# A change to a kernel

A Trainium2 kernel in raw Bass. Each change is traced through the code before it is run; then its result is given, and at the end why.

## The inputs

From the reference program:

~~~python
D_MODEL = 1024
BATCH = 1
SEQ = 1024
DEPTH = 1
EPS = 1e-6
D_CONV = D_MODEL // 2
CONV_K = 3
HEAD_DIM = 64
N_HEADS = (D_MODEL // 2) // HEAD_DIM
N_KV_HEADS = 2
GQA_GROUP = N_HEADS // N_KV_HEADS
D_ATTN = N_HEADS * HEAD_DIM
D_KV = N_KV_HEADS * HEAD_DIM
WINDOW = 128
BLK = 128
D_MIX = D_CONV + D_ATTN
D_IN_PROJ = 3 * D_CONV + D_ATTN + 2 * D_KV
N_EXPERTS = 64
TOP_K = 8
N_GROUPS = 8
TOPK_GROUPS = 4
D_EXPERT = D_MODEL // 4
ROUTED_SCALE = 2.5
MOE_BLK = 128
kernel_name = "hymba_conv_swa_sink_alibi_moe_block"
_drawn_inputs = setup_inputs
def setup_inputs(seed: int = 0) -> dict:
    key = jax.random.key(seed)
    ks = jax.random.split(key, 20)
    f32 = jnp.float32
    nrm = lambda k, shape, scale: jax.random.normal(k, shape, f32) * scale
    gain = lambda k, shape: 1.0 + 0.02 * jax.random.normal(k, shape, f32)
    L = DEPTH
    return {
        "x": jax.random.normal(ks[0], (BATCH, SEQ, D_MODEL), f32),
        "mix_norm_w": gain(ks[1], (L, D_MODEL)),
        "w_in": nrm(ks[2], (L, D_MODEL, D_IN_PROJ), D_MODEL ** -0.5),
        "conv_w": nrm(ks[3], (L, CONV_K, D_CONV), CONV_K ** -0.5),
        "q_norm_w": gain(ks[4], (L, HEAD_DIM)),
        "k_norm_w": gain(ks[5], (L, HEAD_DIM)),
        "sinks": nrm(ks[6], (L, N_HEADS), 0.5),
        "conv_out_norm_w": gain(ks[7], (L, D_CONV)),
        "attn_out_norm_w": gain(ks[8], (L, D_ATTN)),
        "w_out": nrm(ks[9], (L, D_MIX, D_MODEL), D_MIX ** -0.5),
        "ffn_norm_w": gain(ks[10], (L, D_MODEL)),
        "w_router": nrm(ks[11], (L, D_MODEL, N_EXPERTS), D_MODEL ** -0.5),
        "router_bias": nrm(ks[12], (L, N_EXPERTS), 0.01),
        "w_exp_gate": nrm(ks[13], (L, N_EXPERTS, D_MODEL, D_EXPERT), D_MODEL ** -0.5),
        "w_exp_up": nrm(ks[14], (L, N_EXPERTS, D_MODEL, D_EXPERT), D_MODEL ** -0.5),
        "w_exp_down": nrm(ks[15], (L, N_EXPERTS, D_EXPERT, D_MODEL), D_EXPERT ** -0.5),
        "w_sh_gate": nrm(ks[16], (L, D_MODEL, D_EXPERT), D_MODEL ** -0.5),
        "w_sh_up": nrm(ks[17], (L, D_MODEL, D_EXPERT), D_MODEL ** -0.5),
        "w_sh_down": nrm(ks[18], (L, D_EXPERT, D_MODEL), D_EXPERT ** -0.5),
    }
def setup_inputs(seed=0):
    import zlib
    import numpy as np
    out = dict(_drawn_inputs(seed))
    spreads = {}
    factors = {}
    for name, (base, spread) in spreads.items():
        noise = np.random.default_rng([zlib.crc32(name.encode()), seed]).standard_normal(out[name].shape)
        drawn = base * np.exp(spread * noise) if base else spread * noise
        out[name] = __import__('jax').numpy.asarray(drawn.astype(out[name].dtype))
    for name, factor in factors.items():
        out[name] = (out[name] * factor).astype(out[name].dtype)
    return out
~~~

## The kernel

This version passes the check below. Parts that the changes do not touch are left out, as marked.

~~~python
from contextlib import ExitStack
import concourse.bass as bass
from concourse import mybir
F32 = mybir.dt.float32
BF16 = mybir.dt.bfloat16
I32 = mybir.dt.int32
ALU = mybir.AluOpType
ACT = mybir.ActivationFunctionType
AX = mybir.AxisListType
P = 128
EPS = 1e-6
BIG = 1e30
# ... lines 13 to 20 left out
def hymba_moe(nc, x, mix_norm_w, w_in, conv_w, q_norm_w, k_norm_w, sinks, conv_out_norm_w, attn_out_norm_w,
              w_out, ffn_norm_w, w_router, router_bias, w_exp_gate, w_exp_up, w_exp_down, w_sh_gate, w_sh_up,
              w_sh_down, out):
    S, D = x.shape[1], x.shape[2]
# ... lines 25 to 32 left out
    NE = w_router.shape[2]
    FE = w_exp_gate.shape[3]
    NG, TOPG, TOPK = 8, 4, 8
    EG = NE // NG
    NT = S // P
# ... lines 38 to 40 left out
    JMAX = S * TOPK // P + NE
    JT = JMAX + 6
    MIN_TRIPS = S * TOPK // P // 2
# ... lines 44 to 48 left out
    with ExitStack() as ctx:
        def sb(name, shape, dt=F32):
            return ctx.enter_context(nc.sbuf_tensor(name, shape, dt))
        def sem(name):
            return ctx.enter_context(nc.semaphore(name))
# ... lines 54 to 103 left out
        dist_i = setup[:, 0:2 * P].bitcast(I32)
# ... lines 105 to 107 left out
        iota_ji = setup[0:NE, 8 * P:8 * P + JT].bitcast(I32)
        job0 = setup[:, 10 * P:10 * P + 2 * JT].rearrange("p (j c) -> p j c", c=2)
        job_i = setup[:, 13 * P:13 * P + JT].bitcast(I32).rearrange("p (j a) -> p j a", a=1)
# ... lines 111 to 124 left out
        mb = sb("mb", [P, NE])
        mr = sb("mr", [P, NE])
        g8 = sb("g8", [P, NG, 8])
        gs = sb("gs", [P, NG])
        gcmp = sb("gcmp", [P, NG, NG])
        geq = sb("geq", [P, NG, NG])
        rank = sb("rank", [P, NG])
        top = sb("top", [P, 8])
        wsum = sb("wsum", [P, 2])
        w_all = sb("w_all", [P, NT, NE])
        m_all = sb("m_all", [P, NT, NE], BF16)
        msum = sb("msum", [P, NT + 1, NE], BF16)
        pos = sb("pos", [P, NT, NE])
        at[0] = 0
        xg = cut(2 * D).rearrange("p (b n) -> p b n", b=2)
        ysb = cut(2 * D).rearrange("p (b n) -> p b n", b=2)
        x1l = cut(2 * D).rearrange("p (b n) -> p b n", b=2)
        xT = cut(D).rearrange("p (k n) -> p k n", k=KT)
        sg = cut(FE)
        hh = cut(FE)
        hT = cut(FE).rearrange("p (f n) -> p f n", f=FT)
        posi = cut(NT * NE).bitcast(I32)
        chunk = cut(NT * NE)
        within = cut(NT * NE)
        addr = cut(NT * NE).rearrange("p (t e) -> p t e", t=NT)
        eq = cut(8 * NE).rearrange("p (j e) -> p j e", j=8)
        base = cut(2 * NE)
        nbf = cut(NE)
        tab = cut(2 * JT).rearrange("p (j c) -> p j c", c=2)
        cnt_i = sb("cnt_i", [NE, 2], I32)
        nb_bf = sb("nb_bf", [NE, 1], BF16)
        nb_row = sb("nb_row", [NE, P], BF16)
        jend_col = sb("jend_col", [NE, 1])
# ... lines 158 to 164 stand in the diff
        tok_i = sb("tok_i", [P, NT, 8], I32)
        gidx = sb("gidx", [P, 2], I32)
        sidx = sb("sidx", [P, 2], I32)
        s_const_ld = sem("const_ld")
        s_mixw_ld = sem("mixw_ld")
        s_const_pool = sem("const_pool")
        s_const_dve = sem("const_dve")
        s_wout_ld = sem("wout_ld")
        s_init_st = sem("init_st")
        s_u_st = sem("u_st")
        s_u_ld = sem("u_ld")
        s_xn_st = sem("xn_st")
        s_x1_st = sem("x1_st")
        s_x_rms = sem("x_rms")
        s_x_scaled = sem("x_scaled")
        s_uT_ready = sem("uT_ready")
        s_tx = sem("tx")
        s_txn = sem("txn")
        s_tqk = sem("tqk")
        s_ty = sem("ty")
        s_scores = sem("scores")
        s_pt = sem("pt")
        s_pv = sem("pv")
        s_proj = sem("proj")
        s_proj_out = sem("proj_out")
        s_logits = sem("logits")
        s_position = sem("position")
        s_outproj = sem("outproj")
        s_qk_norm = sem("qk_norm")
        s_qkT = sem("qkT")
        s_soft = sem("soft")
        s_exps = sem("exps")
        s_pT_ready = sem("pT_ready")
        s_o_norm = sem("o_norm")
        s_y_sq = sem("y_sq")
        s_y_rms = sem("y_rms")
        s_y_scaled = sem("y_scaled")
        s_yT_ready = sem("yT_ready")
        s_u_ready = sem("u_ready")
        s_conv = sem("conv")
        s_x1_ready = sem("x1_ready")
        s_x1_sq = sem("x1_sq")
        s_xn_ready = sem("xn_ready")
        s_xnT_ready = sem("xnT_ready")
        s_sigm = sem("sigm")
        s_route = sem("route")
        s_pos_ready = sem("pos_ready")
# ... lines 212 to 217 stand in the diff
        s_gu = sem("gu")
        s_silu = sem("silu")
        s_h_ready = sem("h_ready")
        s_th = sem("th")
        s_hT_ready = sem("hT_ready")
        s_down = sem("down")
        s_y_ready = sem("y_ready")
        s_xT_ready = sem("xT_ready")
        s_idx_cp = sem("idx_cp")
        s_added = sem("added")
        s_x_sq = sem("x_sq")
        x_ld = [sem(f"x_ld{b}") for b in range(2)]
        g_ld = [sem(f"g_ld{b}") for b in range(2)]
        r_ld = [sem(f"r_ld{b}") for b in range(2)]
        sh_st = [sem(f"sh_st{b}") for b in range(2)]
        sh_x1 = [sem(f"sh_x1{b}") for b in range(2)]
        win_ld = [sem(f"win_ld_{g}") for g in ("c", "h", "b", "q", "kv")]
        w_ld = [sem(f"w_ld{b}") for b in range(NSLOT)]
        carried = {e.engine: sem(f"carried_{n}") for n, e in
                   (("sp", nc.sync), ("pool", nc.gpsimd), ("dve", nc.vector))}
        N_CONST = 11
        GROUPS = [("c", DC, DC), ("h", 2 * DC, DC), ("b", 0, DC), ("q", 3 * DC, DA), ("kv", 3 * DC + DA, 2 * DKV)]
        NGR = len(GROUPS)
        N_RT = NG + 17
        def first_job_pairs(eng, body, last_first):
            body(0, 0, True)
            with eng.Fori(0, (NSH - 2) // 2) as i:
                body(2 * i + 1, 1, False)
                body(2 * i + 2, 0, False)
            body(NSH - 1, 1, False)
        def front(eng, step):
            step(Tile(0, 0, 0), True, False)
            with eng.Fori(0, (NT - 2) // 2) as i:
# ... lines 251 to 256 stand in the diff
            return ap.to_broadcast(shape)
        block = ctx.enter_context(nc.Block())
        @block.sync
        def _(sp):
            def load_x(T):
                sp.dma_start(x_sb[:, T.par], x2[bass.ds(T.t * P, P), :]).then_inc(x_ld[T.par], 16)
            load_x(Tile(0, 0, 0))
            for g, (_, c0, n) in enumerate(GROUPS):
                sp.dma_start(w_in_sb[:, :, c0:c0 + n], w_in[0].rearrange("(k p) n -> p k n", p=P)[:, :, c0:c0 + n]) \
                  .then_inc(win_ld[g], 16)
                if g == 2:
                    sp.wait_ge(s_const_pool, 15)
            load_x(Tile(1, 1, 0))
            sp.dma_start(w_out_sb, w_out[0].rearrange("(k p) n -> p k n", p=P)).then_inc(s_wout_ld, 16)
            sp.wait_ge(s_const_dve, 6)
            sp.dma_start(table.rearrange("(p j) c -> p j c", p=P), job0[:, :, :]).then_inc(s_init_st, 16)
            sp.dma_start(u_dram[0:2, :], zrow[:, :]).then_inc(s_init_st, 16)
            sp.wait_ge(s_init_st, 32)
            def shift_u(T):
                sp.wait_ge(s_u_ready, T.t + 1)
                sp.dma_start(u_dram[bass.ds(T.t * P + 2, P), :], u_sb).then_inc(s_u_st, 16)
                sp.wait_ge(s_u_st, (T.t + 1) * 16)
                carry(sp)
                sp.wait_ge(s_conv, T.t * 6)
                sp.dma_start(u1, u_dram[bass.ds(T.t * P + 1, P), :]).then_inc(s_u_ld, 16)
                sp.dma_start(u2, u_dram[bass.ds(T.t * P, P), :]).then_inc(s_u_ld, 16)
            def step(T, first, last):
                if not last:
                    shift_u(T.next())
            shift_u(Tile(0, 0, 0))
            def step_x(T, first, last):
                step(T, first, last)
            step_x(Tile(0, 0, 0), True, False)
            sp.wait_ge(s_x1_ready, 1)
            load_x(Tile(2, 0, 1))
            with sp.Fori(0, (NT - 2) // 2 - 1) as i:
# ... lines 293 to 308 left out
            load_w(0, w_sh_gate[0], w_sh_up[0], w_sh_down[0])
            load_w(1, w_exp_gate[0, 0], w_exp_up[0, 0], w_exp_down[0, 0])
            load_w(2, w_exp_gate[0, 1], w_exp_up[0, 1], w_exp_down[0, 1])
            sp.wait_ge(s_outproj, NT)
            load_w(3, w_exp_gate[0, 2], w_exp_up[0, 2], w_exp_down[0, 2])
            sp.wait_ge(s_xn_st, 16 * NT)
            sp.wait_ge(s_x1_st, 16 * NT)
            sp.wait_ge(s_txn, NT)
            sp.wait_ge(s_pv, NT)
            sp.wait_ge(s_route, NT * N_RT)
            def shared_rows(j, par):
                sp.dma_start(xg[:, par], xn_dram[bass.ds(j * P, P), :]).then_inc(r_ld[par], 16)
            def shared_x1(j, par):
                sp.dma_start(x1l[:, par], x1_dram[bass.ds(j * P, P), :]).then_inc(sh_x1[par], 16)
            shared_rows(0, 0)
            shared_rows(1, 1)
            shared_x1(0, 0)
            shared_x1(1, 1)
            def shared_out(j, par):
                sp.wait_ge(s_y_ready, j + 1)
                sp.dma_start(out2[bass.ds(j * P, P), :], ysb[:, par]).then_inc(sh_st[par], 16)
            for j in range(NSH):
                if j + 2 < NSH:
                    sp.wait_ge(s_xg_t, j + 1)
                    shared_rows(j + 2, j % 2)
                if j >= 1:
                    if 1 < j + 1 < NSH:
                        sp.wait_ge(s_y_ready, j)
                        shared_x1(j + 1, (j + 1) % 2)
                    shared_out(j - 1, (j - 1) % 2)
            shared_out(NSH - 1, (NSH - 1) % 2)
            def load_e(e, slot):
                load_w(slot, w_exp_gate[0, bass.ds(e, 1)].rearrange("a k f -> (a k) f"),
                       w_exp_up[0, bass.ds(e, 1)].rearrange("a k f -> (a k) f"),
# ... lines 343 to 349 stand in the diff
                    ended_at = sp.value_load(jend_i[0:1, bass.ds(e - NSLOT, 1)], min_val=0, max_val=JMAX)
                    sp.wait_ge(s_down, ended_at + NSH)
                    load_e(e, (k + 1) % NSLOT)
            n_trips = sp.value_load(trips_i[0:1, 0:1], min_val=MIN_TRIPS, max_val=JMAX // 2 + 1)
            sp.wait_ge(s_added, n_trips * 32 + 16)
            carry(sp)
        @block.gpsimd
        def _(pool):
            def const(dst, src):
                pool.dma_start(dst, src, allow_slow_non_contiguous=True).then_inc(s_const_ld, 16)
            pool.dma_start(mixw[:, :], mix_norm_w[0].rearrange("(k p) -> p k", p=P),
                           allow_slow_non_contiguous=True).then_inc(s_mixw_ld, 16)
            nc.gpsimd.memset(minus_half[:, :], -0.5).then_inc(s_const_pool, 1)
            nc.gpsimd.memset(ident[:, :], 0.0).then_inc(s_const_pool, 1)
            pool.wait_ge(s_const_pool, 2)
            nc.gpsimd.affine_select(out=ident[:, :], in_=ident[:, :], compare_op=ALU.not_equal, fill=1.0, base=0,
                                    pattern=[[-1, P]], channel_multiplier=1).then_inc(s_const_pool, 1)
            def rsqrt(out_, in_, n, sem_, before):
                pool.wait_ge(sem_, before)
                nc.gpsimd.tensor_tensor(out_, in_, minus_half[:, 0:n], ALU.pow).then_inc(sem_, 1)
            def rsqrt_x(T):
                rsqrt(st_x[:, 2:3], st_x[:, 1:2], 1, s_x_rms, T.t * 2 + 1)
            rsqrt_x(Tile(0, 0, 0))
            const(outw[:, 0:KT // 2], conv_out_norm_w[0].rearrange("(k p) -> p k", p=P))
            const(outw[:, KT // 2:KT], attn_out_norm_w[0].rearrange("(k p) -> p k", p=P))
            for h in range(NKV):
                const(qw[h * HD:(h + 1) * HD, :], q_norm_w[0].rearrange("(p a) -> p a", a=1))
                const(kw[h * HD:(h + 1) * HD, :], k_norm_w[0].rearrange("(p a) -> p a", a=1))
            const(sink[:, :], sinks[0].partition_broadcast(P))
            const(convw[:, :, :].rearrange("p k n -> p (k n)"), conv_w[0].rearrange("k n -> (k n)").partition_broadcast(P))
            const(ffnw[:, :], ffn_norm_w[0].partition_broadcast(P))
            const(rbias[:, :], router_bias[0].partition_broadcast(P))
            const(wr[:, :, :].rearrange("p k n -> p (k n)"), w_router[0].rearrange("(p k) n -> p (k n)", k=KT))
            nc.gpsimd.memset(ones_bf[:, :], 1.0).then_inc(s_const_pool, 1)
# ... lines 384 to 427 left out
            for t in range(NT):
                pool.wait_ge(s_post_idx, 6 * (t + 1))
                for j in range(8):
                    n = t * 8 + j
                    pool.indirect_dma_start(out=table[:, :],
                                            out_offset=bass.IndirectOffsetOnAxis(ap=slot_i[:, n:n + 1], axis=0),
                                            in_=pay[:, t, j, :], in_offset=None).then_inc(s_sc_tab, 16)
            pool.wait_ge(s_sc_tab, 16 * NT * 8)
            pool.dma_start(tab[:, :, :], table.rearrange("(p j) c -> p j c", p=P)).then_inc(s_added, 16)
            tab_i = tab[:, :, :].bitcast(I32)
            def gather(j, par, copies):
                pool.wait_ge(s_xg_t, j - 1)
                nc.gpsimd.tensor_copy(gidx[:, par:par + 1], tab_i[:, bass.ds(j - NSH, 1), 0:1]
                                      .rearrange("p a b -> p (a b)")).then_inc(s_idx_cp, 1)
                pool.wait_ge(s_idx_cp, copies + 1)
                carry(pool)
                pool.indirect_dma_start(out=xg[:, par], out_offset=None, in_=xn_dram[:, :],
                                        in_offset=bass.IndirectOffsetOnAxis(ap=gidx[:, par:par + 1], axis=0),
                                        bounds_check=S - 1, oob_is_err=False).then_inc(g_ld[par], 16)
            def scatter(j, par, copies):
                nc.gpsimd.tensor_copy(sidx[:, par:par + 1], tab_i[:, bass.ds(j - NSH, 1), 0:1]
                                      .rearrange("p a b -> p (a b)")).then_inc(s_idx_cp, 1)
                pool.wait_ge(s_idx_cp, copies + 1)
                pool.wait_ge(s_y_ready, j + 1)
                pool.wait_ge(s_added, (j - (NSH - 1)) * 16)
                carry(pool)
                pool.indirect_dma_start(out=out2[:, :],
                                        out_offset=bass.IndirectOffsetOnAxis(ap=sidx[:, par:par + 1], axis=0),
                                        in_=ysb[:, par], in_offset=None, bounds_check=S - 1,
                                        oob_is_err=False, compute_op=ALU.add).then_inc(s_added, 16)
            pool.wait_ge(s_added, 16)
            gather(NSH, 0, 0)
            gather(NSH + 1, 1, 1)
# ... lines 461 to 473 stand in the diff
        @block.tensor
        def _(pe):
            def mm(out_, lhsT, rhs, start, stop):
                return nc.tensor.matmul(out_, lhsT, rhs, start=start, stop=stop)
            def t_x(T):
                pe.wait_ge(s_x_scaled, T.t + 1)
                for k in range(KT):
                    i = nc.tensor.transpose(psT[:, k, :], xs[:, k * P:(k + 1) * P], ident[:, :])
                i.then_inc(s_tx, 1)
            def project(T, g):
                _, c0, n = GROUPS[g]
                bank = (NGR * T.par + g) % 2
                if g == 0:
                    pe.wait_ge(s_uT_ready, T.t + 1)
                if not (isinstance(T.t, int) and T.t == 0 and g < 2):
                    pe.wait_ge(s_proj_out, T.t * NGR + (g - 1))
                for k in range(KT):
                    i = mm(psP[:, bank, 0:n], uT[:, k, :], w_in_sb[:, k, c0:c0 + n], k == 0, k == KT - 1)
                i.then_inc(s_proj, 1)
            def t_qk(T):
                pe.wait_ge(s_qk_norm, (T.t + 1) * 8)
                for hp in range(HP):
                    nc.tensor.transpose(psT[:, hp, :], qn[:, hp * P:(hp + 1) * P], ident[:, :])
                nc.tensor.transpose(psT[:, HP, :], kn[:, :], ident[:, :]).then_inc(s_tqk, 1)
            def scores(T, first):
                pe.wait_ge(s_qkT, (T.t + 1) * 2)
                if not first:
                    pe.wait_ge(s_x1_ready, T.t)
                for kv in range(NKV):
                    r = slice(kv * HD, (kv + 1) * HD)
                    for hp in range(HP):
                        h = kv * HP + hp
                        o = psW[:, h // 2, (h % 2) * 2 * P:(h % 2 + 1) * 2 * P]
# ... lines 507 to 605 left out
            pe.wait_ge(s_post, 4)
# ... lines 607 to 609 left out
            pe.wait_ge(s_post, 6)
# ... lines 611 to 623 left out
                for k in range(KT):
                    if isinstance(w0, int):
                        w = wts[:, w0:w0 + 2 * GUW]
                    else:
                        w = wts[:, bass.ds(w0, 2 * GUW)]
                    rhs = w.rearrange("p (m k f) -> p m k f", m=2, k=KT)[:, :, k, :]
                    i = mm(psP[:, par, :].rearrange("p (m f) -> p m f", m=2), xT[:, k, :], rhs, k == 0, k == KT - 1)
                i.then_inc(s_gu, 1)
            def t_h(j):
                pe.wait_ge(s_h_ready, j + 1)
                for f in range(FT):
                    i = nc.tensor.transpose(psW[:, 0, f * P:(f + 1) * P], hh[:, f * P:(f + 1) * P], ident[:, :])
                i.then_inc(s_th, 1)
            def down(j, w0):
                pe.wait_ge(s_hT_ready, j + 1)
                if not (isinstance(j, int) and j == 0):
                    pe.wait_ge(s_y_ready, j)
                for n in range(2):
                    for f in range(FT):
                        o = 2 * GUW + f * D + n * 512
                        rhs = wts[:, w0 + o:w0 + o + 512] if isinstance(w0, int) else wts[:, bass.ds(w0 + o, 512)]
                        i = mm(psW[:, 2 + n, :], hT[:, f, :], rhs, f == 0, f == FT - 1)
                i.then_inc(s_down, 1)
            pe.wait_ge(w_ld[0], 48)
            t_job(0, 0, r_ld, 1)
            for j in range(NSH):
                gate_up(j, j % 2, 0)
                if j + 1 < NSH:
                    t_job(j + 1, (j + 1) % 2, r_ld, (j + 1) // 2 + 1)
                else:
                    t_job(NSH, 0, g_ld, 1)
                if j >= 1:
                    down(j - 1, 0)
# ... lines 657 to 665 stand in the diff
                    now = pe.value_load(ring_i[0:1, bass.ds(r + 1, 1)], min_val=1, max_val=NE)
                    for sl in range(NSLOT):
                        loads = (now + (NSLOT - sl)) // NSLOT
                        pe.wait_ge(w_ld[sl], (loads + (1 >> loads)) * 48)
                    gate_up(r + NSH, k, (now % NSLOT) * SLOTW)
# ... lines 671 to 676 stand in the diff
        def _(act):
            A = nc.scalar.activation
            def x_square(T):
                act.wait_ge(x_ld[T.par], (T.half + 1) * 16)
                A(junk[:, :], x_sb[:, T.par], ACT.Square, accum_out=st_x[:, 0:1]).then_inc(s_x_sq, 1)
            def x_scale(T):
                act.wait_ge(s_x_rms, (T.t + 1) * 2)
                if not isinstance(T.t, int) or T.t >= 1:
                    act.wait_ge(s_tx, T.t)
                A(xs, x_sb[:, T.par], ACT.Copy, scale=st_x[:, 2:3]).then_inc(s_x_scaled, 1)
            def read_group(T, g):
                name, _, n = GROUPS[g]
                bank = (NGR * T.par + g) % 2
                dst = {"c": c_sb, "h": h_sb, "b": b_sb, "q": q_sb}.get(name)
                if name == "kv":
                    dst = kv_sb[:, T.par, :]
                zero = isinstance(T.t, int) and T.t == 0
                if not zero:
                    if name == "c":
                        act.wait_ge(s_conv, T.t * 6)
                        act.wait_ge(s_u_st, T.t * 16)
                    if name == "h":
                        act.wait_ge(s_u_ready, T.t)
                    if name == "b":
                        act.wait_ge(s_conv, T.t * 6)
                    if name in "qkv":
                        act.wait_ge(s_qk_norm, T.t * 8)
                    if name == "kv":
                        act.wait_ge(s_pv, T.t)
                act.wait_ge(s_proj, T.t * NGR + g + 1)
                A(dst, psP[:, bank, 0:n], ACT.Copy).then_inc(s_proj_out, 1)
            def read_qk(T, first):
                act.wait_ge(s_tqk, T.t + 1)
# ... lines 710 to 778 left out
                    read_group(N, 3)
                    read_group(N, 4)
                    read_qk(N, False)
                x1_square(T)
            T0 = Tile(0, 0, 0)
            x_square(T0)
            x_scale(T0)
            for g in range(NGR):
                read_group(T0, g)
            act.wait_ge(s_const_ld, 16 * N_CONST)
            read_qk(T0, True)
            front(act, step)
            TL = Tile(NT - 1, 1, NT // 2 - 1)
            read_xn(TL)
            sigmoid(TL)
            def silu(j, par):
                act.wait_ge(s_gu, j + 1)
                if not (isinstance(j, int) and j == 0):
                    act.wait_ge(s_h_ready, j)
                A(sg, psP[:, par, 0:FE], ACT.Silu).then_inc(s_silu, 1)
            def read_h(j):
                act.wait_ge(s_th, j + 1)
                if not (isinstance(j, int) and j == 0):
                    act.wait_ge(s_down, j)
                A(hT.rearrange("p f n -> p (f n)"), psW[:, 0, 0:FE], ACT.Copy).then_inc(s_hT_ready, 1)
            def read_y(j, par, static):
                act.wait_ge(s_down, j + 1)
                if static:
                    act.wait_ge(sh_st[0], 8 * NSH)
                    act.wait_ge(sh_st[1], 8 * NSH)
                else:
                    act.wait_ge(s_added, (j - NSH) * 16)
                A(ysb[:, par], psW[:, 2:4, :].rearrange("p a n -> p (a n)"), ACT.Copy).then_inc(s_y_ready, 1)
            act.wait_ge(s_y_sq, 2 * NT)
# ... lines 813 to 831 stand in the diff
            V = nc.vector
            def mean_eps(tmp, src, n, sem_):
                V.tensor_scalar(tmp, src, 1.0 / n, EPS, ALU.mult, ALU.add).then_inc(sem_, 1)
            def constants():
                dve.wait_ge(s_const_pool, 15)
                V.memset(one_col[:, :], 1.0).then_inc(s_const_dve, 1)
                V.memset(zrow[:, :], 0.0).then_inc(s_const_dve, 1)
                V.memset(msum[:, 0, :], 0.0).then_inc(s_const_dve, 1)
                V.memset(job0[:, :, :], 0.0).then_inc(s_const_dve, 1)
                V.tensor_copy(iota_j[:, :], iota_ji).then_inc(s_const_dve, 1)
                dve.wait_ge(s_const_dve, 5)
                V.tensor_copy(job0[:, :, 0:1].bitcast(I32), job_i[:, :, :]).then_inc(s_const_dve, 1)
                V.tensor_copy(pay[:, :, :, 0:1].bitcast(I32).rearrange("p t j a -> p t (j a)"), tok_i[:, :, :]) \
                 .then_inc(s_const_dve, 1)
                V.tensor_copy(dist, dist_i).then_inc(s_const_dve, 1)
                dve.wait_ge(s_const_dve, 8)
                V.tensor_scalar(far, dist, 0.0, -BIG, ALU.is_lt, ALU.mult).then_inc(s_const_dve, 1)
                V.tensor_scalar(far_b, dist, float(P), -BIG, ALU.is_ge, ALU.mult).then_inc(s_const_dve, 1)
                dve.wait_ge(s_const_dve, 10)
                V.tensor_tensor(far, far, far_b, ALU.add).then_inc(s_const_dve, 1)
                dve.wait_ge(s_const_dve, 11)
                for h in range(NH):
                    V.scalar_tensor_tensor(out=bias[:, h, :], in0=dist, scalar=-(2.0 ** (-8.0 * (h + 1) / NH)),
                                           in1=far, op0=ALU.mult, op1=ALU.add).then_inc(s_const_dve, 1)
                dve.wait_ge(s_const_dve, 11 + NH)
                dve.wait_ge(s_const_ld, 16 * N_CONST)
            def x_rms(T):
                dve.wait_ge(s_x_sq, T.t + 1)
                mean_eps(st_x[:, 1:2], st_x[:, 0:1], D, s_x_rms)
            def read_uT(T):
                dve.wait_ge(s_tx, T.t + 1)
                if not (isinstance(T.t, int) and T.t == 0):
                    dve.wait_ge(s_proj, T.t * NGR)
                V.tensor_tensor(uT, psT[:, :, :], bc(mixw[:, :].unsqueeze(2), [P, KT, P]), ALU.mult) \
                 .then_inc(s_uT_ready, 1)
            def u_mul(T):
                dve.wait_ge(s_proj_out, T.t * NGR + 2)
                V.tensor_tensor(u_sb, c_sb, h_sb, ALU.mult).then_inc(s_u_ready, 1)
            def conv(T):
# ... lines 871 to 874 left out
                V.tensor_tensor(u2, u2, convw[:, 0, :], ALU.mult).then_inc(s_conv, 1)
                V.tensor_tensor(u1, u1, convw[:, 1, :], ALU.mult).then_inc(s_conv, 1)
                dve.wait_ge(s_conv, b + 2)
                V.tensor_tensor(u2, u2, u1, ALU.add).then_inc(s_conv, 1)
                dve.wait_ge(s_conv, b + 3)
                V.tensor_tensor(u1, u_sb, convw[:, 2, :], ALU.mult).then_inc(s_conv, 1)
                dve.wait_ge(s_conv, b + 4)
                V.tensor_tensor(u2, u2, u1, ALU.add).then_inc(s_conv, 1)
# ... lines 883 to 885 left out
                V.tensor_tensor(y_conv, u2, b_sb, ALU.mult).then_inc(s_conv, 1)
            def qk_norm(T):
# ... lines 888 to 892 left out
                V.tensor_tensor(dsq[:, :], q_sb, q_sb, ALU.mult).then_inc(s_qk_norm, 1)
                dve.wait_ge(s_qk_norm, b + 1)
                V.tensor_reduce(st_q[:, 0, 0:NH], dsq[:, :].rearrange("p (h d) -> p h d", h=NH), AX.X, ALU.add) \
                 .then_inc(s_qk_norm, 1)
                dve.wait_ge(s_qk_norm, b + 2)
                V.tensor_tensor(dsq[:, 0:DKV], k, k, ALU.mult).then_inc(s_qk_norm, 1)
                dve.wait_ge(s_qk_norm, b + 3)
                V.tensor_reduce(st_q[:, 0, NH:NH + NKV], dsq[:, 0:DKV].rearrange("p (h d) -> p h d", h=NKV), AX.X,
                                ALU.add).then_inc(s_qk_norm, 1)
# ... lines 902 to 904 left out
                V.tensor_tensor(qn.rearrange("p (h v d) -> p v h d", h=HP, v=NKV),
                                q_sb.rearrange("p (v h d) -> p v h d", h=HP, v=NKV),
                                bc(st_q[:, 2, 0:NH].rearrange("p (v h) -> p v h", v=NKV).unsqueeze(3),
                                   [P, NKV, HP, HD]), ALU.mult).then_inc(s_qk_norm, 1)
                V.tensor_tensor(kn[:, :].rearrange("p (h d) -> p h d", h=NKV), k.rearrange("p (h d) -> p h d", h=NKV),
                                bc(st_q[:, 2, NH:NH + NKV].unsqueeze(2), [P, NKV, HD]), ALU.mult) \
                 .then_inc(s_qk_norm, 1)
            def soft_a(T, first):
# ... lines 913 to 916 left out
                V.scalar_tensor_tensor(out=s_sb[:, :, a:2 * P],
                                       in0=psW[:, :, :].rearrange("p b (c k) -> p (b c) k", c=2)[:, :, a:2 * P],
                                       scalar=float(HD) ** -0.5, in1=bias[:, :, a:2 * P], op0=ALU.mult,
                                       op1=ALU.add).then_inc(s_soft, 1)
            def soft_b(T, first):
# ... lines 922 to 928 left out
                V.tensor_scalar(st_s[:, 2, :], st_s[:, 1, :], -1.0, None, ALU.mult).then_inc(s_soft, 1)
                V.tensor_tensor(st_s[:, 3, :], sink[:, :], st_s[:, 1, :], ALU.subtract).then_inc(s_soft, 1)
            def o_norm(T):
                b = T.t * 3
                dve.wait_ge(s_exps, (T.t + 1) * 9)
                V.tensor_tensor(st_s[:, 6, :], st_s[:, 4, :], st_s[:, 5, :], ALU.add).then_inc(s_o_norm, 1)
# ... lines 935 to 940 left out
                V.tensor_tensor(y_attn.rearrange("p (h d) -> p h d", h=NH),
                                psW[:, 0, :].rearrange("p (h d) -> p h d", h=NH),
                                bc(st_s[:, 7, :].unsqueeze(2), [P, NH, HD]), ALU.mult).then_inc(s_o_norm, 1)
# ... lines 944 to 946 left out
            def read_yT(T):
# ... lines 948 to 950 left out
                V.tensor_tensor(yT, psT[:, :, :], bc(outw[:, :].unsqueeze(2), [P, KT, P]), ALU.mult) \
                 .then_inc(s_yT_ready, 1)
            def x1_add(T):
                dve.wait_ge(s_outproj, T.t + 1)
                V.tensor_tensor(x1, psW[:, 2:4, :].rearrange("p a n -> p (a n)"), x_sb[:, T.par], ALU.add) \
                 .then_inc(s_x1_ready, 1)
            def xn_make(T):
# ... lines 958 to 961 left out
                V.scalar_tensor_tensor(out=xn.rearrange("t (k p) -> t p k", k=KT),
                                       in0=x1.rearrange("t (p k) -> t p k", k=KT), scalar=st_n[:, 2:3],
                                       in1=ffnw[:, :].rearrange("t (p k) -> t p k", k=KT), op0=ALU.mult,
                                       op1=ALU.mult).then_inc(s_xn_ready, 1)
            def route(T):
# ... lines 967 to 974 left out
                done(V.tensor_tensor(bi[:, :], sc[:, :], rbias[:, :], ALU.add))
# ... lines 976 to 978 left out
                done(V.tensor_tensor(gs[:, :], g8[:, :, 0], g8[:, :, 1], ALU.add))
# ... lines 980 to 983 left out
                done(V.tensor_tensor(geq[:, :, :], geq[:, :, :], gtri[:, :, :], ALU.mult))
                done(V.tensor_tensor(gcmp[:, :, :], gcmp[:, :, :], geq[:, :, :], ALU.add))
                done(V.tensor_reduce(rank[:, :], gcmp[:, :, :], AX.X, ALU.add))
                done(V.tensor_scalar(rank[:, :], rank[:, :], TOPG - 0.5, -BIG, ALU.is_gt, ALU.mult))
                done(V.tensor_tensor(mb[:, :].rearrange("p (g e) -> p g e", g=NG),
                                     bi[:, :].rearrange("p (g e) -> p g e", g=NG),
                                     bc(rank[:, :].unsqueeze(2), [P, NG, EG]), ALU.add))
# ... lines 991 to 997 left out
                done(V.tensor_tensor(msum[:, bass.ds(T.t + 1, 1), :].rearrange("p a e -> p (a e)"), m,
                                     msum[:, bass.ds(T.t, 1), :].rearrange("p a e -> p (a e)"), ALU.add), False)
                done(V.tensor_tensor(mb[:, :], sc[:, :], m, ALU.mult))
                done(V.tensor_reduce(wsum[:, 0:1], mb[:, :], AX.X, ALU.add))
                done(V.reciprocal(wsum[:, 1:2], wsum[:, 0:1]))
                V.tensor_scalar(w, mb[:, :], wsum[:, 1:2], SCALE_ROUTED, ALU.mult, ALU.mult).then_inc(s_route, 1)
# ... lines 1004 to 1035 left out
            read_uT(T0)
            constants()
            u_mul(T0)
            qk_norm(T0)
            conv(T0)
            front(dve, step)
            TL = Tile(NT - 1, 1, NT // 2 - 1)
            xn_make(TL)
            route(TL)
            read_pos(TL)
            dve.wait_ge(s_pre_pe, 1)
            V.tensor_scalar(cnt_i[:, 0:1], psW[0:NE, 1, 0:1], float(P - 1), None, ALU.add).then_inc(s_post, 1)
            dve.wait_ge(s_post, 1)
            V.tensor_scalar(cnt_i[:, 1:2], cnt_i[:, 0:1], 7, None, ALU.arith_shift_right).then_inc(s_post, 1)
            dve.wait_ge(s_post, 2)
            V.tensor_copy(nb_bf[:, :], cnt_i[:, 1:2]).then_inc(s_post, 1)
            dve.wait_ge(s_post, 3)
            V.tensor_copy(nb_row[:, :], bc(nb_bf[:, :], [NE, P])).then_inc(s_post, 1)
            dve.wait_ge(s_txn, NT)
            dve.wait_ge(s_xn_st, 16 * NT)
            dve.wait_ge(s_x1_st, 16 * NT)
            dve.wait_ge(s_post_pe, 1)
            V.tensor_copy(jend_col[:, :], psW[0:NE, 0, 2 * NE:2 * NE + 1]).then_inc(s_post, 1)
            dve.wait_ge(s_post, 5)
            V.tensor_scalar(ended[:, :], iota_j[:, :], jend_col[:, 0:1], None, ALU.is_ge).then_inc(s_post, 1)
            V.tensor_copy(base, psW[:, 0, 0:2 * NE]).then_inc(s_post, 1)
            V.memset(ring_i[:, 0:1], 0).then_inc(s_post, 1)
            dve.wait_ge(s_post, 8)
            V.tensor_copy(jend_i[:, :], base[:, NE:2 * NE]).then_inc(s_post_pe, 1)
            dve.wait_ge(s_post_pe, 3)
            V.tensor_scalar(ring_i[:, 1:JT + 1], psW[:, 1, 0:JT], 1.0, float(NE), ALU.add, ALU.min) \
             .then_inc(s_post_pe, 1)
            V.tensor_scalar(trips_i[:, 1:2], base[:, 2 * NE - 1:2 * NE], 1.0, None, ALU.add).then_inc(s_post_pe, 1)
# ... lines 1069 to 1094 stand in the diff
                dve.wait_ge(s_post_idx, b + 1)
                V.tensor_scalar(slot_i[:, t * 8:(t + 1) * 8], tops[:, t, :], -1.0, None, ALU.add) \
                 .then_inc(s_post_idx, 1)
                V.tensor_tensor(eq, bc(addr[:, t, :].unsqueeze(1), [P, 8, NE]), bc(tops[:, t, :].unsqueeze(2), [P, 8, NE]),
                                ALU.is_equal).then_inc(s_post_idx, 1)
                dve.wait_ge(s_post_idx, b + 3)
                V.tensor_tensor(eq, eq, bc(w_all[:, t, :].unsqueeze(1), [P, 8, NE]), ALU.mult).then_inc(s_post_idx, 1)
                dve.wait_ge(s_post_idx, b + 4)
                V.tensor_reduce(nbf[:, 0:8], eq, AX.X, ALU.add).then_inc(s_post_idx, 1)
                dve.wait_ge(s_post_idx, b + 5)
                V.tensor_copy(pay[:, t, :, 1], nbf[:, 0:8]).then_inc(s_post_idx, 1)
            def read_xT(j):
                dve.wait_ge(s_xg_t, j + 1)
                if not (isinstance(j, int) and j == 0):
                    dve.wait_ge(s_gu, j)
                V.tensor_copy(xT, psT[:, :, :]).then_inc(s_xT_ready, 1)
            def h_mul(j, par, w):
                dve.wait_ge(s_silu, j + 1)
                if not (isinstance(j, int) and j == 0):
                    dve.wait_ge(s_th, j)
                V.scalar_tensor_tensor(out=hh.rearrange("t (f p) -> t p f", f=FT),
                                       in0=sg.rearrange("t (p f) -> t p f", f=FT), scalar=w,
                                       in1=psP[:, par, FE:2 * FE].rearrange("t (p f) -> t p f", f=FT),
                                       op0=ALU.mult, op1=ALU.mult).then_inc(s_h_ready, 1)
            def add_shared(j, par):
                dve.wait_ge(s_down, j + 1)
                dve.wait_ge(sh_x1[par], 16 * (j // 2 + 1))
                if j >= 2:
                    dve.wait_ge(sh_st[par], 16 * (j // 2))
                V.tensor_tensor(ysb[:, par], psW[:, 2:4, :].rearrange("p a n -> p (a n)"), x1l[:, par], ALU.add) \
                 .then_inc(s_y_ready, 1)
            read_xT(0)
            slots(0)
            for j in range(NSH):
                h_mul(j, j % 2, one_col[:, 0:1])
                read_xT(j + 1)
                if j >= 1:
                    add_shared(j - 1, (j - 1) % 2)
                for t in range(2 * j + 1, min(2 * j + 3, NT)):
                    slots(t)
            dve.wait_ge(s_added, 16)
            more = dve.value_load(trips_i[0:1, 1:2], min_val=MIN_TRIPS - 1, max_val=JMAX // 2)
            h_mul(NSH, 0, tab[:, 0, 1:2])
            add_shared(NSH - 1, (NSH - 1) % 2)
# ... lines 1139 to 1149 stand in the diff
def kernel(**inputs):
    import numpy as _np
    import concourse.bacc as _bacc
    from concourse import mybir as _mybir
    from concourse.bass_utils import run_bass_kernel_spmd as _run
    nc = _bacc.Bacc("TRN2", target_bir_lowering=False, num_devices=1)
    arrays, args = {}, []
    for name in _INS:
        a = _np.ascontiguousarray(inputs[name])
        arrays[f"in_{name}_dram"] = a
        args.append(nc.dram_tensor(f"in_{name}_dram", a.shape, _mybir.dt.from_np(a.dtype), kind="ExternalInput").ap())
    shape = inputs["x"].shape
    args.append(nc.dram_tensor("out_0_dram", shape, _mybir.dt.from_np(_np.dtype("float32")),
                               kind="ExternalOutput").ap())
    hymba_moe(nc, *args)
    r = _run(nc, [arrays], core_ids=[0])
    return r.results[0]["out_0_dram"]
~~~

## The check

Each version is built for the chip and then run in the instruction-level simulator with its race detector on. The run must end, and the outputs must be finite and agree with the reference within bounds. A version can fail by a data race, a semaphore race, a deadlock, NaN or inf, wrong values, a read of memory that it has not written, or a refusal by the build. The simulator fills memory that was never written with NaN and refuses most reads of bytes that still belong to an earlier tile.

## Change 1, to the kernel above

~~~diff
--- before.py
+++ after.py
@@ -158,7 +158,7 @@
         ended = sb("ended", [NE, JT], BF16)
         ring_i = sb("ring_i", [P, JT + 1], I32)
         jend_i = sb("jend_i", [P, NE], I32)
-        trips_i = sb("trips_i", [P, 2], I32)
+        trips_i = sb("trips_i", [P, 6], I32)
         tops = sb("tops", [P, NT, 8])
         slot_i = sb("slot_i", [P, NT * 8], I32)
         pay = sb("pay", [P, NT, 8, 2])
@@ -212,6 +212,7 @@
         s_pre_pe = sem("pre_pe")
         s_post = sem("post")
         s_post_pe = sem("post_pe")
+        s_trips = sem("trips")
         s_post_idx = sem("post_idx")
         s_sc_tab = sem("sc_tab")
         s_xg_t = sem("xg_t")
@@ -251,6 +252,14 @@
                 step(Tile(2 * i + 1, 1, i), False, False)
                 step(Tile(2 * i + 2, 0, i + 1), False, False)
             step(Tile(NT - 1, 1, NT // 2 - 1), False, True)
+        def job_pairs(eng, c, pair):
+            full = eng.value_load(trips_i[0:1, 2 + c:3 + c], min_val=MIN_TRIPS // 2 - c, max_val=(JMAX // 2 + 1) // 2)
+            odd = eng.value_load(trips_i[0:1, 4 + c:5 + c], min_val=0, max_val=1)
+            with eng.Fori(0, full) as i:
+                pair(i * 2)
+                pair(i * 2 + 1)
+            with eng.Fori(0, odd) as i:
+                pair(i + full * 2)
         def carry(eng):
             eng.sem_inc(carried[eng.engine], 1)
         def bc(ap, shape):
@@ -343,7 +352,7 @@
                        w_exp_down[0, bass.ds(e, 1)].rearrange("a k f -> (a k) f"))
             sp.wait_ge(s_down, NSH)
             load_e(3, 0)
-            sp.wait_ge(s_post, 10)
+            sp.wait_ge(s_trips, 3)
             with sp.Fori(0, (NE - NSLOT) // NSLOT) as i:
                 for k in range(NSLOT):
                     e = i * NSLOT + NSLOT + k
@@ -461,13 +470,14 @@
             gather(NSH + 2, 0, 2)
             for b in range(2):
                 pool.wait_ge(sh_st[b], 8 * NSH)
-            pool.wait_ge(s_post, 10)
+            pool.wait_ge(s_trips, 3)
             trips = pool.value_load(trips_i[0:1, 0:1], min_val=MIN_TRIPS, max_val=JMAX // 2 + 1)
-            with pool.Fori(0, trips) as i:
+            def pair(i):
                 for k in range(2):
                     j = i * 2 + (NSH + k)
                     gather(j + 3, 1 - k, i * 4 + (3 + 2 * k))
                     scatter(j, k, i * 4 + (4 + 2 * k))
+            job_pairs(pool, 0, pair)
             pool.wait_ge(g_ld[0], trips * 16 + 32)
             pool.wait_ge(g_ld[1], trips * 16 + 16)
             pool.wait_ge(s_added, trips * 32 + 16)
@@ -657,9 +667,9 @@
                 if j == 0:
                     pe.wait_ge(s_post, 7)
                 t_h(j)
-            pe.wait_ge(s_post, 10)
+            pe.wait_ge(s_trips, 3)
             trips = pe.value_load(trips_i[0:1, 0:1], min_val=MIN_TRIPS, max_val=JMAX // 2 + 1)
-            with pe.Fori(0, trips) as i:
+            def pair(i):
                 for k in range(2):
                     r = i * 2 + k
                     was = pe.value_load(ring_i[0:1, bass.ds(r, 1)], min_val=0, max_val=NE)
@@ -671,6 +681,7 @@
                     t_job(r + NSH + 1, 1 - k, g_ld, i + (1 + k))
                     down(r + NSH - 1, (was % NSLOT) * SLOTW)
                     t_h(r + NSH)
+            job_pairs(pe, 0, pair)
             last = pe.value_load(ring_i[0:1, bass.ds(trips * 2, 1)], min_val=0, max_val=NE)
             down(trips * 2 + (NSH - 1), (last % NSLOT) * SLOTW)
         @block.scalar
@@ -813,19 +824,20 @@
             for j in range(NSH):
                 silu(j, j % 2)
                 read_h(j)
-            act.wait_ge(s_post, 10)
+            act.wait_ge(s_trips, 3)
             more = act.value_load(trips_i[0:1, 1:2], min_val=MIN_TRIPS - 1, max_val=JMAX // 2)
             silu(NSH, 0)
             read_h(NSH)
             silu(NSH + 1, 1)
             read_y(NSH, 0, True)
             read_h(NSH + 1)
-            with act.Fori(0, more) as i:
+            def pair(i):
                 for k in range(2):
                     j = i * 2 + (NSH + 2 + k)
                     silu(j, k)
                     read_y(j - 1, 1 - k, False)
                     read_h(j)
+            job_pairs(act, 1, pair)
             read_y(more * 2 + (NSH + 1), 1, False)
         @block.vector
         def _(dve):
@@ -1069,26 +1081,31 @@
             dve.wait_ge(s_post_pe, 5)
             V.tensor_scalar(trips_i[:, 0:1], trips_i[:, 1:2], 1, None, ALU.arith_shift_right).then_inc(s_post, 1)
             dve.wait_ge(s_post, 9)
-            V.tensor_scalar(trips_i[:, 1:2], trips_i[:, 0:1], -1.0, None, ALU.add).then_inc(s_post, 1)
+            V.tensor_scalar(trips_i[:, 1:2], trips_i[:, 0:1], -1.0, None, ALU.add).then_inc(s_trips, 1)
+            dve.wait_ge(s_trips, 1)
+            V.tensor_scalar(trips_i[:, 2:4], trips_i[:, 0:2], 1, None, ALU.arith_shift_right).then_inc(s_trips, 1)
+            dve.wait_ge(s_trips, 2)
+            V.scalar_tensor_tensor(out=trips_i[:, 4:6], in0=trips_i[:, 2:4], scalar=-2.0, in1=trips_i[:, 0:2],
+                                   op0=ALU.mult, op1=ALU.add).then_inc(s_trips, 1)
             V.tensor_copy(posi, pos[:, :, :].rearrange("p t e -> p (t e)")).then_inc(s_post, 1)
+            dve.wait_ge(s_post, 10)
+            V.tensor_scalar(posi, posi, 7, None, ALU.arith_shift_right).then_inc(s_post, 1)
             dve.wait_ge(s_post, 11)
-            V.tensor_scalar(posi, posi, 7, None, ALU.arith_shift_right).then_inc(s_post, 1)
+            V.tensor_copy(chunk, posi).then_inc(s_post, 1)
             dve.wait_ge(s_post, 12)
-            V.tensor_copy(chunk, posi).then_inc(s_post, 1)
-            dve.wait_ge(s_post, 13)
             V.scalar_tensor_tensor(out=within, in0=chunk, scalar=-float(P),
                                    in1=pos[:, :, :].rearrange("p t e -> p (t e)"), op0=ALU.mult, op1=ALU.add) \
              .then_inc(s_post, 1)
-            dve.wait_ge(s_post, 14)
+            dve.wait_ge(s_post, 13)
             V.scalar_tensor_tensor(out=within, in0=within, scalar=float(JT), in1=chunk, op0=ALU.mult, op1=ALU.add) \
              .then_inc(s_post, 1)
-            dve.wait_ge(s_post, 15)
+            dve.wait_ge(s_post, 14)
             V.tensor_tensor(addr, within.rearrange("p (t e) -> p t e", t=NT),
                             bc(base[:, 0:NE].unsqueeze(1), [P, NT, NE]), ALU.add).then_inc(s_post, 1)
-            dve.wait_ge(s_post, 16)
+            dve.wait_ge(s_post, 15)
             V.scalar_tensor_tensor(out=addr, in0=addr, scalar=1.0, in1=m_all[:, :, :], op0=ALU.add, op1=ALU.mult) \
              .then_inc(s_post, 1)
-            dve.wait_ge(s_post, 17)
+            dve.wait_ge(s_post, 16)
             def slots(t):
                 b = 6 * t
                 V.max(tops[:, t, :], addr[:, t, :]).then_inc(s_post_idx, 1)
@@ -1139,11 +1156,12 @@
             read_xT(NSH + 1)
             h_mul(NSH + 1, 1, tab[:, 1, 1:2])
             read_xT(NSH + 2)
-            with dve.Fori(0, more) as i:
+            def pair(i):
                 for k in range(2):
                     j = i * 2 + (NSH + 2 + k)
                     h_mul(j, k, tab[:, bass.ds(i * 2 + (2 + k), 1), 1:2].rearrange("p a b -> p (a b)"))
                     read_xT(j + 1)
+            job_pairs(dve, 1, pair)
 _INS = ["x", "mix_norm_w", "w_in", "conv_w", "q_norm_w", "k_norm_w", "sinks", "conv_out_norm_w", "attn_out_norm_w",
         "w_out", "ffn_norm_w", "w_router", "router_bias", "w_exp_gate", "w_exp_up", "w_exp_down", "w_sh_gate",
         "w_sh_up", "w_sh_down"]
~~~

### Trace

**Step 1. Inventory of the hunks.**
- `trips_i` grows from [P, 2] to [P, 6] I32, 16 more bytes per partition.
- A new semaphore `s_trips` is added.
- A new helper `job_pairs(eng, c, pair)` reads columns 2+c and 4+c and runs two Fori loops.
- SP waits `s_trips` 3 instead of `s_post` 10 before reading `jend_i`.
- Pool and PE make the same swap, and their loops become `job_pairs(..., 0, pair)`.
- ACT makes the same swap, and its loop becomes `job_pairs(act, 1, pair)`.
- DVE increments `s_trips` with the "more" write, adds two ops on columns 2:4 and 4:6, and lowers the later `s_post` waits by one.
- The DVE job loop becomes `job_pairs(dve, 1, pair)`.

**Step 2. Constants.** S=1024, TOPK=8, P=128 and NE=64 give JMAX = 64+64 = 128, JT = 134 and MIN_TRIPS = 32. Column 1 first holds J+1, column 0 becomes (J+1)>>1 = trips, and column 1 then becomes trips-1 = more. J is at least 64, so trips ≥ 32 and more ≥ 31.

**Step 3. Are the declared ranges true?** For c=0, full = trips>>1 is at least 16, and `MIN_TRIPS // 2 - c` is 16. For c=1, 31>>1 = 15, and the bound is 15. The upper bound is 65//2 = 32. J is at most 127 in practice, so trips ≤ 64 and full ≤ 32. `odd` lies in 0..1. All ranges hold.

**Step 4. Column arithmetic.** `trips_i[:, 2:4]` is [trips>>1, more>>1]. Columns 4:6 are -2·[2:4] + [0:2], that is, the two remainders. With trips=37 and more=36, columns 2:4 are 18, 18 and columns 4:6 are 1, 0. `2 + c:3 + c` and `4 + c:5 + c` pick the right pair for each c. The Vector engine computes in fp32 internally, which is exact for these integers; the shift is on I32 in and out, the form already used on column 0. In the combining op both inputs start at partition 0 of SBUF, so the quadrant hazard does not arise.

**Step 5. DVE read-after-write order.** The DRAIN does not make a same-engine read safe, so each dependency needs a wait.
- Column 0 (`s_post` 9) is followed by `dve.wait_ge(s_post, 9)`.
- Column 1 goes to `s_trips` 1, followed by wait 1.
- Columns 2:4 go to 2, followed by wait 2, then the combining op goes to 3.
- Column 1 is overwritten only after its reader, the shift, finished at 9.

Each dependency on this path has its wait.

**Step 6. Renumbered `s_post`.** After 9, the increments are posi copy 10, wait 10, shift 11, wait 11, chunk 12, wait 12, within 13, wait 13, within 14, wait 14, addr 15, wait 15, addr 16, wait 16. Seven increments end at 16 and every wait equals the total reached, so there is no overshoot. Printed waits elsewhere use 4, 6, 7 and 8 and earlier, unchanged. PE lines 607 to 609 and 611 to 623 are left out, so any further `s_post` wait there cannot be seen.

**Step 7. What did `s_post` 10 guarantee besides `trips_i`?** It covered `ring_i` and `jend_i`. Both are written with `s_post_pe` increments, and DVE runs `dve.wait_ge(s_post_pe, 5)` and `dve.wait_ge(s_post, 9)` before the first `s_trips` increment. A wait for `s_trips` 3 therefore inherits both, as well as `ring_i[:, 0:1]` (`s_post` 8). SP's `jend_i` read and PE's `ring_i` reads stay ordered. All increments of `s_trips` come from DVE, with waits between them, so 3 has one meaning.

**Step 8. Who orders DVE's own read of column 5?** DVE waits `s_trips` only up to 2, and the write of columns 4:6 raises it to 3. Does `eng.value_load(trips_i[0:1, 5:6])` on DVE race with it? Before `job_pairs(dve, 1, pair)` DVE runs `h_mul(NSH, ...)`, which has `dve.wait_ge(s_silu, j + 1)` with j=NSH=8, so it needs 9. The ninth silu is ACT's `silu(NSH, 0)`, issued after `act.wait_ge(s_trips, 3)`. The chain is column write, `s_trips` 3, ACT, `s_silu` 9, DVE wait, value_load. Column 3 (2) is covered too. The earlier `more` load reads column 1, covered by `dve.wait_ge(s_trips, 1)`. Ordered, though indirectly.

**Step 9. Other engines' reads.** Pool, PE and ACT each run `wait_ge(s_trips, 3)` before `value_load` and before `job_pairs`. SP loads trips column 0 later, after its own wait of 3. No later write to `trips_i` is printed.

**Step 10. Loop coverage, c=0, trips=37.** full=18, odd=1. The first loop calls pair(0), pair(1), pair(2), pair(3), up to pair(34), pair(35). The second calls pair(0 + 36). That is 37 calls in order. With trips=36: 0..35, and the second loop has zero trips. For c=1, more=35: 17 double trips give 0..33, then pair(34). The argument is the old loop index, so every formula inside (`i * 4 + (3 + 2 * k)`, `i + (1 + k)`, `(j - NSH) * 16`) gets its old value. Copies at i=36 are 147, 148, 149 and 150, continuing from 143..146 at i=35. Parities come from k and do not shift.

**Step 11. Zero-trip loop.** Since more = trips-1, exactly one of the two remainders is 0, so some engines always meet `Fori(0, odd)` with odd=0. Earlier runtime bounds were at least 31. If the loop tested only at its end, an extra pair would run and wait on counts nobody supplies. The printed code does not show the loop's lowering, and the Trainium skill does not say. A counted loop with `min_val=0` declared is ordinarily tested before entry; this remains the main residual risk.

**Step 12. Index bounds at the largest declared values.** In the tail, i=0 and full=32 give argument 64. The gather index in `tab` is 2·64+1+3 = 132, below 134. The ring index is r+1 = 130, below 135. DVE's `tab` index is 128+2+1 = 131. The old maximum, trips 65 with i=64, gave the same 132. In the main loop, i=31 gives at most 63.

**Step 13. Tail values after the loops.** Pool still uses `trips * 16 + 32`, PE `ring_i[trips * 2]` and ACT `more * 2 + (NSH + 1)`, all loaded before. On DVE `more` is now unused, which is harmless. `full` is a loaded value that the loops do not rewrite, so using it inside the second loop is not stale. Longer loop bodies can cost instruction fetch time and more registers; the printed lines show no limit exceeded.

**Step 14. Weighing.** No race, miscount or range error appears. The riskiest new access is DVE's read of `trips_i` column 5, closed by `dve.wait_ge(s_silu, j + 1)` in `h_mul(NSH, ...)` together with `act.wait_ge(s_trips, 3)`. What remains open is the zero-trip loop and register pressure. The forecast is that the version passes.

Verdict before the run: it passes the check (chance of passing: 85 in 100).

### Result

The version deadlocked.

~~~text
DeadlockException: Deadlock detected!
simulate(): machine quiescent with 5 timeline(s) still parked — deadlock:
  The program has branches, so an instruction said to be still to come may never run.
  Core 0: ACT is stuck at I-3765 (RegisterAlu, just before kernel.py:809): gu (Sem151) is 102 and must be >= 103. Everything found on this core that adds to it has run; PE I-3178 (Matmult, kernel.py:487) is the last in program order.
  Core 0: DVE is stuck at I-4839 (RegisterAlu, just before kernel.py:1132): silu (Sem152) is 102 and must be >= 103. ACT I-3767 (Activation, kernel.py:809) would add 1, but comes 1 instruction after I-3765, where ACT is stuck; 1 more instruction would add to it.
  Core 0: PE is stuck at I-4885 (EventSemaphore, just after kernel.py:487): barrier_Pool_Activation_PE_DVE_SP_release (Sem97) is 0 and must be >= 1. PL I-4892 (EventSemaphore) would add 4, but comes 12 instructions after I-4951, where PL is stuck.
  Core 0: PL is stuck at I-4951 (FusedRegOps, just before kernel.py:463): y_ready (Sem157) is 101 and must be >= 102. ACT I-3774 (Activation, kernel.py:822) would add 1, but comes 3 instructions after I-3765, where ACT is stuck; 2 more instructions would add to it.
  Core 0: SP is stuck at I-381 (EventSemaphore, just after kernel.py:362): added (Sem160) is 1504 and must be >= 1520. PL I-1021 (DMACopy, kernel.py:463) adds 16 on each pass of its loop, and PL is stuck in that loop at I-4951; 1 more instruction would add to it.
~~~

## Trying a fix

Step 11 named it: a zero-trip `Fori(0, odd)` runs its body once. PE ends at `gu` 102 = 8 + 2·47, so `more` is 46 and `odd` is 0; ACT and DVE still enter pair 47, needing 103. Both counts must stay at least 1: `(n - 1) >> 1` and the remainder.

~~~diff
--- before.py
+++ after.py
@@ -254,10 +254,11 @@
             step(Tile(NT - 1, 1, NT // 2 - 1), False, True)
         def job_pairs(eng, c, pair):
-            full = eng.value_load(trips_i[0:1, 2 + c:3 + c], min_val=MIN_TRIPS // 2 - c, max_val=(JMAX // 2 + 1) // 2)
-            odd = eng.value_load(trips_i[0:1, 4 + c:5 + c], min_val=0, max_val=1)
+            full = eng.value_load(trips_i[0:1, 2 + c:3 + c], min_val=(MIN_TRIPS - 1 - c) // 2,
+                                  max_val=(JMAX // 2 - 1) // 2)
+            rest = eng.value_load(trips_i[0:1, 4 + c:5 + c], min_val=1, max_val=2)
             with eng.Fori(0, full) as i:
                 pair(i * 2)
                 pair(i * 2 + 1)
-            with eng.Fori(0, odd) as i:
+            with eng.Fori(0, rest) as i:
                 pair(i + full * 2)
         def carry(eng):
@@ -353,5 +354,5 @@
             sp.wait_ge(s_down, NSH)
             load_e(3, 0)
-            sp.wait_ge(s_trips, 3)
+            sp.wait_ge(s_trips, 4)
             with sp.Fori(0, (NE - NSLOT) // NSLOT) as i:
                 for k in range(NSLOT):
@@ -471,5 +472,5 @@
             for b in range(2):
                 pool.wait_ge(sh_st[b], 8 * NSH)
-            pool.wait_ge(s_trips, 3)
+            pool.wait_ge(s_trips, 4)
             trips = pool.value_load(trips_i[0:1, 0:1], min_val=MIN_TRIPS, max_val=JMAX // 2 + 1)
             def pair(i):
@@ -668,5 +669,5 @@
                     pe.wait_ge(s_post, 7)
                 t_h(j)
-            pe.wait_ge(s_trips, 3)
+            pe.wait_ge(s_trips, 4)
             trips = pe.value_load(trips_i[0:1, 0:1], min_val=MIN_TRIPS, max_val=JMAX // 2 + 1)
             def pair(i):
@@ -825,5 +826,5 @@
                 silu(j, j % 2)
                 read_h(j)
-            act.wait_ge(s_trips, 3)
+            act.wait_ge(s_trips, 4)
             more = act.value_load(trips_i[0:1, 1:2], min_val=MIN_TRIPS - 1, max_val=JMAX // 2)
             silu(NSH, 0)
@@ -1084,6 +1085,8 @@
             V.tensor_scalar(trips_i[:, 1:2], trips_i[:, 0:1], -1.0, None, ALU.add).then_inc(s_trips, 1)
             dve.wait_ge(s_trips, 1)
-            V.tensor_scalar(trips_i[:, 2:4], trips_i[:, 0:2], 1, None, ALU.arith_shift_right).then_inc(s_trips, 1)
+            V.tensor_scalar(trips_i[:, 2:4], trips_i[:, 0:2], -1.0, None, ALU.add).then_inc(s_trips, 1)
             dve.wait_ge(s_trips, 2)
+            V.tensor_scalar(trips_i[:, 2:4], trips_i[:, 2:4], 1, None, ALU.arith_shift_right).then_inc(s_trips, 1)
+            dve.wait_ge(s_trips, 3)
             V.scalar_tensor_tensor(out=trips_i[:, 4:6], in0=trips_i[:, 2:4], scalar=-2.0, in1=trips_i[:, 0:2],
                                    op0=ALU.mult, op1=ALU.add).then_inc(s_trips, 1)
~~~

With 47 and 46 pairs, `full` becomes 23 and 22 and `rest` 1 and 2, so neither loop is empty and the calls total 47 and 46. The new DVE op raises the final `s_trips` count to 4, and all four waits follow. The tighter maximum of 31 is true because at most 127 blocks exist; it keeps the largest argument at 63 and the gather index at 130. A second fault in the longer loops remains possible but seems unlikely. Chance of passing: 88 in 100.

The patched version passed the check.

The run confirms that the counts agree once neither loop is empty; the patched version was not run on a chip. This cures the fault and keeps the two-pair unrolling. It gives up the last double trip when a count is even, and adds a DVE op before the four waits. "Both counts must stay at least 1" holds for this repair only: a branch that skips an empty tail would also do. The limit of 31 was not tested alone.

## Why change 1 failed

The deciding rule is that a `Fori` whose run-time count is 0 still runs its body once. The message does not say so; its counts show it, and the passing run with both counts at least 1 agrees. Before the change the run-time pair loops took `trips` and `more`, at least 32 and 31, so none could be empty.

A chip run was not made. With this loop lowering the program asks for an increment that nobody issues, and the Trainium skill's page on debugging hangs lists unsatisfiable semaphore waits as a cause.

The trace in hindsight. Step 11 had the fault in hand and let it go. It saw that "exactly one of the two remainders is 0" and that a loop tested only at its end would run an extra pair. It then closed on "ordinarily tested before entry", which nothing printed supports; `min_val=0` in `value_load` bounds a value and says nothing about the branch.

Step 10's "the second loop has zero trips" rests on the same assumption. Its c=1 case, more=35, has remainder 1 and is counted correctly, but no even value of `more` was followed there.

The passing kernel never exercised a zero count in its pair loops, so its pass was no evidence for one. Step 11's own parity finding meant that, under this lowering, no input escapes: an even `trips` gives PE and Pool the extra pair, an odd one gives it to ACT and DVE. Step 14 left the zero-trip loop open, yet its statement that no miscount appears was false.

To carry over. When a change gives a run-time `Fori` a count that can be 0, such as the odd remainder of a loop unrolled by two, treat the body as running once and compare each engine's waits with the increments supplied; either keep the count at least 1, as with a tail of one or two, or put a real branch round the optional body.
